# A change to a kernel

A Trainium2 kernel in raw Bass. Each change is traced through the code before it is run; then its result is given, and at the end why.

## The inputs

From the reference program:

~~~python
D_MODEL = 1024
BATCH = 1
SEQ = 256
DEPTH = 1
NSA_WIDTH = D_MODEL // 2
POOL_WIDTH = D_MODEL // 4
SGU_WIDTH = D_MODEL // 4
MIX_WIDTH = NSA_WIDTH + POOL_WIDTH + SGU_WIDTH
NSA_HEADS = 8
NSA_KV_GROUPS = 2
HEADS_PER_GROUP = NSA_HEADS // NSA_KV_GROUPS
HEAD_DIM = NSA_WIDTH // NSA_HEADS
KV_WIDTH = NSA_KV_GROUPS * HEAD_DIM
GATE_WIDTH = NSA_HEADS * 3
CMP_STRIDE = 16
CMP_LEN = 2 * CMP_STRIDE
CMP_HIDDEN = 2 * HEAD_DIM
SEL_BLOCK = 64
SEL_TOPK = 16
N_LOCAL_SEL = 2
SEL_RATIO = SEL_BLOCK // CMP_STRIDE
SEL_AGG = (1.0, 2.0, 2.0, 2.0, 1.0)
FORCE_SCORE = 1e9
WINDOW = 512
Q_BLOCK = 128
REL_BUCKETS = 32
REL_MAX_DIST = 1024
POOL_WINDOWS = (2, 4, 8, 16)
POOL_GROUPS = len(POOL_WINDOWS)
POOL_CH = POOL_WIDTH // POOL_GROUPS
SGU_GROUPS = 4
SGU_CH = SGU_WIDTH // SGU_GROUPS
SGU_CHUNK = 128
IN_WIDTHS = (NSA_WIDTH, KV_WIDTH, KV_WIDTH, KV_WIDTH, KV_WIDTH, KV_WIDTH, KV_WIDTH,
             GATE_WIDTH, POOL_WIDTH, SGU_WIDTH, SGU_WIDTH)
MEM_LEN = 256
def setup_inputs(seed=0):
    out = dict(first_inputs(seed))
    for name, value in second_inputs(seed + 1).items():
        if name != "x":
            out[name + "_2"] = value
    return out
def setup_inputs(seed=0):
    import zlib
    import numpy as np
    out = dict(_drawn_inputs(seed))
    spreads = {}
    factors = {'cmp_b1': 8.0,
     'cmp_b2': 8.0,
     'sgu_norm_b': 8.0,
     'conv_b': 6.794,
     'norm_mix_2': 5.807,
     'gdn_norm_2': 8.0,
     'dsa_q_norm_2': 8.0,
     'dsa_k_norm_2': 8.0,
     'conv_dw_b_2': 8.0,
     'conv_ln_g_2': 64.0,
     'conv_ln_b_2': 43.938,
     'norm_mem_2': 8.0,
     'norm_cross_2': 8.0,
     'xa_q_norm_2': 8.0,
     'xa_k_norm_2': 8.0,
     'norm_mlp_2': 15.185}
    for name, (base, spread) in spreads.items():
        noise = np.random.default_rng([zlib.crc32(name.encode()), seed]).standard_normal(out[name].shape)
        drawn = base * np.exp(spread * noise) if base else spread * noise
        out[name] = __import__('jax').numpy.asarray(drawn.astype(out[name].dtype))
    for name, factor in factors.items():
        out[name] = (out[name] * factor).astype(out[name].dtype)
    return out
~~~

## The kernel

This version passes the check below. Parts that the changes do not touch are left out, as marked.

~~~python
from contextlib import ExitStack
import numpy as np
# ... lines 3 to 8 stand in the diff
P = 128
SEQ = 256
TT = SEQ // P
D = 1024
KD = D // P
EPS = 1e-6
MASKED = -1e30
HEADS = 8
# ... lines 17 to 21 left out
NCMP = SEQ // CMP_STRIDE - 1
CMP_PAIRS = CMP_LEN // 2
MEM_HEADS = 4
FFN = ((11 * D // 4) // 128) * 128
FFN_PAIRS = FFN // P
# ... lines 27 to 31 left out
CHUNK = 64
# ... lines 33 to 38 left out
MLP_UNITS = 4 * D // 256
# ... lines 40 to 48 left out
def columns(spec):
    at, out = 0, {}
    for name, width in spec:
        out[name] = (at, at + width)
        at += width
    return out, at
PAR, NPAR = columns([
    ("gains", 8 * KD), ("cmp_pos", 2 * CMP_PAIRS), ("cmp_b1", 2), ("cmp_w2", 128), ("cmp_b2k", 1),
    ("cmp_b2v", 128), ("relb", HEADS), ("pool_w", 128), ("pool_scale", 2), ("sgu_g", 256), ("sgu_b", 256),
    ("sgu_wT", 512), ("sgu_bias", 256),
    ("conv_w", FFN_PAIRS * 6), ("conv_b", FFN_PAIRS * 2), ("gdn_conv", 48), ("a_log", 1), ("dt_bias", 1),
# ... lines 60 to 67 left out
GAIN = {n: i for i, n in enumerate(["mix", "memkv", "mem", "ffn", "mix2", "mem2", "cross", "mlp"])}
def shape_constants():
    c = np.zeros((P, NCON), np.float32)
    def put(name, a):
        lo, hi = CON[name]
        c[:a.shape[0], lo:hi] = a.reshape(a.shape[0], hi - lo)
# ... lines 74 to 88 left out
    for g, w in enumerate(POOL_WINDOWS):
# ... lines 90 to 98 left out
    return h
RING = 5
# ... lines 101 to 106 stand in the diff
STATS = [(n, t) for n in ("mix", "memkv", "out_post", "mem", "wo_post", "ffn", "down_post", "mix2", "mem2", "cross", "mlp") for t in range(TT)] + [
    ("sgu", t) for t in range(TT)]
NSTAT = len(STATS)
def plan():
    tiles = [("bias_row",), ("bias_cmp",)]
    def norm(stage):
        tiles.extend(("normT", stage, t, half) for t in range(TT) for half in range(2))
# ... lines 114 to 128 left out
    norm("ffn")
    tiles.extend(("up", j) for j in range(FFN_PAIRS))
# ... lines 131 to 144 left out
    tiles.extend((n, t) for n in ("kA", "vA", "kk", "qk") for t in range(TT))
# ... lines 146 to 163 left out
    norm("mlp")
    tiles.extend(("m1", j) for j in range(MLP_UNITS))
    units = ["q0", "q1", "kcvc", "ksvs", "kwvw", "gates", "pool", "u", "v", "cmp_w1k", "cmp_w1v"]
    for product in ("mk", "mv", "out", "mq", "wo"):
        units += [(product, c) for c in range(4)]
    for j in range(FFN_PAIRS + DOWN_LAG):
        if j < FFN_PAIRS:
            units.append(("up", j))
        if j >= DOWN_LAG and j % 2 == 1:
            units.append(("down", (j - DOWN_LAG) // 2))
    units += ["cq", "ck", "ab", "ug0", "ug1"] + [("qkv", i) for i in range(6)] + [("z", 0), ("z", 1)]
    units += [("xk", 0), ("xk", 1), ("xv", 0), ("xv", 1)] + [("out2", i) for i in range(4)]
    units += [("xq", 0), ("xq", 1), ("xwo", 0), ("xwo", 1)]
    for j in range(MLP_UNITS + MLP_LAG):
        if j < MLP_UNITS:
            units.append(("m1", j))
        if j >= MLP_LAG:
            units.append(("m2", j - MLP_LAG))
    fills = []
    for product in ("mv", "o", "out", "wo", "down", "xv", "out2", "xwo", "m2"):
        fills += [(product, i) for i in range(2 if product in ("o", "xv") else 4)]
    return tiles, units, fills
def block_kernel(nc, a, out):
    ctx = ExitStack()
    with ctx:
        def sb(name, shape):
            return ctx.enter_context(nc.sbuf_tensor(name, shape, F32))
        def sem(name):
            return ctx.enter_context(nc.semaphore(name))
        ring = sb("weight_ring", [P, RING, 2048])
        x = sb("x_res", [P, TT, D])
        xn = sb("x_normed", [P, TT, D])
        hT = sb("hT", [P, KD, SEQ])
        mixT = sb("mixT", [P, KD, SEQ])
        par = sb("par", [P, NPAR])
        con = sb("con", [P, NCON])
# ... lines 200 to 206 stand in the diff
        def parc(name):
            return par[:, PAR[name][0]:PAR[name][1]]
        def conc(name):
            return con[:, CON[name][0]:CON[name][1]]
        def cut(at, *shape):
            n = int(np.prod(shape))
            assert at + n <= ARENA
            v = arena[:, at:at + n]
            if len(shape) == 1:
# ... lines 216 to 221 stand in the diff
        ident = conc("ident")
        gains = parc("gains").rearrange("p (s k) -> p s k", k=KD)
        tiles, units, fills = plan()
        TILE = {n: i for i, n in enumerate(tiles)}
        UNIT = {n: i for i, n in enumerate(units)}
        FILL = {n: i for i, n in enumerate(fills)}
        tile_full = sem("tile_full")
        tile_read = [sem(f"tile_read{b}") for b in range(NB)]
        acc_full = sem("acc_full")
        acc_read = sem("acc_read")
        unit_loaded = [sem(f"unit_loaded{s}") for s in range(RING)]
        unit_spent = sem("unit_spent")
# ... lines 234 to 237 left out
        def drained(name):
            return tile_read[TILE[name] % NB], TILE[name] // NB + 1
        def reader(name):
            return tile_read[TILE[name] % NB]
        def acc(name):
            return accs[FILL[name] % 4]
        def acc_filled(name):
            return acc_full, FILL[name] + 1
        def acc_drained(name):
            return acc_read, FILL[name] + 1
        def weights(name, *shape):
            v = ring[:, UNIT[name] % RING, :]
# ... lines 250 to 255 stand in the diff
        consts_in = sem("consts_in")
        x_in = [sem(f"x_in{t}") for t in range(TT)]
# ... lines 258 to 280 left out
        gated = sem("ffn_gated")
# ... lines 282 to 314 left out
        conv_mix = sem("conv_mix_ready")
        o_mix = sem("gdn_mix_ready")
# ... lines 317 to 322 stand in the diff
        pairs = cut(3072, 2, GROUPS, SEQ)
        blocks = cut(4096, 2, CMP_PAIRS, GROUPS, NCMP)
# ... lines 325 to 342 left out
        kmT = cut(16384, KD, SEQ)
        vm = cut(18432, TT, D)
# ... lines 345 to 349 left out
        pool_d = cut(19552, 2, SEQ)
        qmT = cut(0, KD, SEQ)
# ... lines 352 to 360 stand in the diff
        dqT = cut(1024, 2, SEQ)
        dqiT = cut(1536, 2, SEQ)
# ... lines 363 to 396 left out
        xqT = cut(4096, XA_HEADS, SEQ)
        xq_sq = cut(5120, XA_HEADS, SEQ)
# ... lines 399 to 406 stand in the diff
            chunk2[f"xk{i}"] = (xkT[:, 2 * i:2 * i + 2, :], mixT[:, 2 * i:2 * i + 2, :], 1.0 / P, EPS, "xk_norm")
        for i in range(4):
# ... lines 409 to 414 left out
        ACROSS = {n: i for i, n in enumerate(chunk2)}
        STATI = {n: i for i, n in enumerate(STATS)}
# ... lines 417 to 419 left out
        hT_free = {"mix": None, "memkv": full(("v",)), "mem": acc_filled(("mv", 3)), "ffn": full(("mq", 3))}
        hT_free.update({"mix2": full(("up", FFN_PAIRS - 1)), "mem2": full(("z", 1)), "cross": acc_filled(("xv", 1)),
                        "mlp": full(("xq", 1))})
        LAST_OF_UNIT = {u: full((u,)) for u in ("q0", "q1", "kcvc", "ksvs", "kwvw", "gates", "pool", "u", "v")}
        LAST_OF_UNIT.update({"cmp_w1k": full(("cmp_h",)), "cmp_w1v": full(("cmp_h",))})
        LAST_OF_UNIT.update({u: full(u) for u in units if u in TILE})
        LAST_OF_UNIT.update({u: full((u,)) for u in ("cq", "ck", "ug0", "ug1")})
        LAST_OF_UNIT["ab"] = full(("widx",))
        spent = 0
        last_unit = {}
        for u in units:
            if isinstance(u, tuple) and u not in TILE:
                last_unit[u[0]] = u
        SPENT = {}
        for u in units:
            if u in LAST_OF_UNIT:
                continue
            product = u[0]
            if last_unit[product] == u:
                LAST_OF_UNIT[u] = acc_filled((product, 1 if product == "xv" else 3))
            else:
                spent += 1
                SPENT[u] = spent
                LAST_OF_UNIT[u] = (unit_spent, spent)
# ... lines 444 to 451 left out
        def source(u):
            at = {"q0": 0, "q1": 256, "kcvc": 512, "ksvs": 768, "kwvw": 1024, "gates": 1280, "pool": 1304,
                  "u": 1560, "v": 1816}
            if u in at:
                n = 24 if u == "gates" else 256
                return (KD, n), cols(w_in, at[u], n)
# ... lines 458 to 460 left out
            if u in at2:
                lo, n = at2[u]
                return (KD, n), cols(w_in2, lo, n)
            kind, i = u
            wide = {"mk": "w_mk", "mq": "w_mq"}
            tall = {"mv": "w_mv", "out": "w_out", "wo": "w_mo", "down": "w_down"}
            if kind in wide:
                return (KD, 256), cols(a[wide[kind]].rearrange("(k p) c -> p k c", p=P), 256 * i, 256)
            if kind in tall:
                return (2, D), rows(a[tall[kind]], i)
            if kind == "up":
                return (KD, 256), cols(w_up, 256 * i, 256)
            if kind == "qkv":
                return (KD, 256), cols(w_in2, 256 * i, 256)
            if kind == "z":
                return (KD, 256), cols(w_in2, 1536 + 256 * i, 256)
            if kind == "xk":
                return (KD, 256), cols(xa_wkv, 256 * i, 256)
            if kind == "xv":
                return (4, 512), xa_wkv[:, 4 * i:4 * i + 4, 512:1024]
            if kind == "xq":
                return (KD, 256), cols(a["xa_wq"].rearrange("(k p) c -> p k c", p=P), 256 * i, 256)
            if kind == "m1":
                return (KD, 256), cols(a["mlp_w1"].rearrange("(k p) c -> p k c", p=P), 256 * i, 256)
            return (2, D), rows(a[{"out2": "w_out2", "xwo": "xa_wo", "m2": "mlp_w2"}[kind]], i)
        block = ctx.enter_context(nc.Block())
        @block.sync
        def _(sp):
# ... lines 489 to 495 stand in the diff
            sp.dma_start(x[:, 1, :], a["x"][P:2 * P, :]).then_inc(x_in[1], 16)
            for u in units:
                load(u)
            for t in range(TT):
                sp.wait_ge(*acc_drained(("m2", 2 * t + 1)))
                sp.dma_start(out[P * t:P * t + P, :], x[:, t, :]).then_inc(out_done, 16)
            sp.wait_ge(out_done, 16 * TT)
        @block.gpsimd
        def _(pool):
            chain = [0]
            def link(ins):
                chain[0] += 1
                ins.then_inc(pool_chain, 1)
                pool.wait_ge(pool_chain, chain[0])
# ... lines 510 to 512 left out
            def rstd(name, halves, n=D):
# ... lines 514 to 518 left out
            def load_post_gain(n):
# ... lines 520 to 522 left out
                pool.dma_start(post_gain[:, :], bass.AP(tensor=g.tensor, offset=g.offset, ap=[[0, P], [1, D]])).then_inc(gain_in, 16)
# ... lines 524 to 540 left out
            for g, w in enumerate(POOL_WINDOWS):
                dst = spare[g]
                link(pool.tensor_tensor(dst[:, :, 16:272], src[:, :, 16:272], src[:, :, 16 - w // 2:272 - w // 2], ALU.add))
                half = slice(64 * (g % 2), 64 * (g % 2) + 64)
                link(pool.tensor_copy(pool_s[half, g // 2, :], dst[half, g // 2, 16:272]))
                src = dst
            link(pool.tensor_tensor(pool_s, pool_s, conc("inv_count").rearrange("p (c t) -> p c t", c=2), ALU.mult))
            pool.tensor_tensor(pool_d, pool_s, pool_a[:, :, 16:272], ALU.subtract).then_inc(pooled, 1)
# ... lines 549 to 554 left out
            for name in STATS:
                if name[0] in ("mem2", "cross", "mlp"):
# ... lines 557 to 559 left out
                if name in (("mem", 1), ("ffn", 1)):
# ... lines 561 to 565 left out
            for t in range(TT):
                pool.wait_ge(picked, t + 1)
                link(pool.tensor_scalar(dmask[t], idx_score[t], -3.2e38, 1.0, ALU.is_le, ALU.subtract))
# ... lines 569 to 580 left out
            for stage in ("cross", "mlp"):
                for t in range(TT):
                    rstd((stage, t), False)
        @block.scalar
        def _(act):
            chain = [0]
            def link(ins):
                chain[0] += 1
                ins.then_inc(act_chain, 1)
                act.wait_ge(act_chain, chain[0])
            def square(name, views):
                if STATI[name]:
                    act.wait_ge(squares, STATI[name])
                for j, v in enumerate(views):
                    ins = act.activation(junk[:, 0:v.shape[-1]], v, ACT.Square, accum_out=stat(name, j))
# ... lines 596 to 598 left out
            def drain(name, dst, src, func=ACT.Copy, **kw):
# ... lines 600 to 610 left out
            act.wait_ge(*full(("normT", "mix", 1, 1)))
# ... lines 612 to 617 left out
            for j, u in enumerate(("ksvs", "kwvw")):
                name = (u,)
                drain(name, keysT[:, j, :], bank(name)[:, 0:SEQ])
                act.activation(values[:, j, :, :], bank(name)[:, SEQ:512].rearrange("p (t d) -> p t d", t=TT),
                               ACT.Copy).then_inc(reader(name), 1)
# ... lines 623 to 652 left out
            for t in range(TT):
                for half in range(2):
                    f = ("mv", 2 * t + half)
                    act.wait_ge(*acc_filled(f))
                    act.activation(vm[:, t, 512 * half:512 * half + 512], acc(f)[:, :], ACT.Copy).then_inc(acc_read, 1)
            for i in range(2):
                f = ("o", i)
                act.wait_ge(*acc_filled(f))
                act.activation(mixT[:, 2 * i:2 * i + 2, :], acc(f)[:, :].rearrange("p (c t) -> p c t", c=2),
                               ACT.Copy).then_inc(acc_read, 1)
            def post_squares(product, stage):
                for t in range(TT):
                    act.wait_ge(*acc_filled((product, 2 * t + 1)))
                    square((stage, t), [acc((product, 2 * t + half))[:, :] for half in range(2)])
            def next_squares(stage, n_updates):
                for t in range(TT):
                    act.wait_ge(x_done, n_updates + t + 1)
                    square((stage, t), [x[:, t, :]])
# ... lines 671 to 675 left out
            for t in range(TT):
                for hp in range(2):
# ... lines 678 to 681 left out
                        ins = act.activation(mprobs[t][:, h, :], bank(("ms", t, hp))[:, SEQ * j:SEQ * j + SEQ], ACT.Exp,
                                             bias=msoft[:, t, 0, h:h + 1], accum_out=msoft[:, t, 1, h:h + 1])
# ... lines 684 to 691 stand in the diff
                name = ("up", j)
                act.wait_ge(*full(name))
                if j >= 3:
                    act.wait_ge(gated, j - 2)
                for g in range(2):
                    ins = act.activation(conv[j % 3][:, g, :], bank(name)[:, SEQ * g:SEQ * g + SEQ], ACT.Identity,
                                         scale=cw[:, j, g, 2:3], bias=cb[:, j, g:g + 1])
                ins.then_inc(tap2, 1)
            def gate_gelu(j):
                act.wait_ge(*drained(("up", j)))
                if j >= 2:
                    act.wait_ge(gated, j - 1)
# ... lines 704 to 710 stand in the diff
            next_squares("mix2", 4)
            def across_squares(tag):
                raw, sq = chunk2[tag][:2]
                act.activation(sq, raw, ACT.Square).then_inc(across_sq, 1)
# ... lines 715 to 722 left out
            act.activation(kidxT, bank(("ck",))[:, SEQ:512], ACT.Copy).then_inc(reader(("ck",)), 1)
# ... lines 724 to 731 left out
            act.activation(dv, bank(("dk",))[:, SEQ:SEQ + P].rearrange("p (t d) -> p t d", t=TT), ACT.Copy
# ... lines 733 to 737 left out
            def gdn_last_tap(i):
                name = ("qkv", i)
                act.wait_ge(*full(name))
                for c in range(2):
                    ins = act.activation(qkv[:, 2 * i + c, :], bank(name)[:, SEQ * c:SEQ * c + SEQ], ACT.Copy,
# ... lines 743 to 767 left out
            act.wait_ge(*full(("normT", "mix2", 1, 1)))
# ... lines 769 to 780 left out
            for t in range(TT):
                act.wait_ge(*acc_filled(("xv", t)))
                act.activation(xv[:, t, :], acc(("xv", t))[:, :], ACT.Copy).then_inc(acc_read, 1)
# ... lines 784 to 815 left out
            act.activation(conv_sq, conv_y, ACT.Square).then_inc(conv_sq_ready, 1)
# ... lines 817 to 833 left out
            def squares_of_sum(product, stage):
                for t in range(TT):
                    act.wait_ge(*acc_drained((product, 2 * t + 1)))
                    square((stage, t), [x[:, t, :]])
# ... lines 838 to 846 left out
            for t in range(TT):
                for hp in range(2):
# ... lines 849 to 852 left out
                        ins = act.activation(xprobs[t][:, h, :], bank(("xs", t, hp))[:, SEQ * j:SEQ * j + SEQ], ACT.Exp,
                                             bias=xsoft[:, t, 0, h:h + 1], accum_out=xsoft[:, t, 1, h:h + 1])
# ... lines 855 to 865 stand in the diff
            def link(ins):
                chain[0] += 1
                ins.then_inc(dve_chain, 1)
                dve.wait_ge(dve_chain, chain[0])
            def scale_rows(stage, src):
# ... lines 871 to 876 stand in the diff
                    dve.wait_ge(*free)
                for t in range(TT):
                    for half in range(2):
                        name = ("normT", stage, t, half)
                        dve.wait_ge(*full(name))
                        g = gains[:, GAIN[stage], 4 * half:4 * half + 4].unsqueeze(2).broadcast_to([P, 4, P])
# ... lines 883 to 888 stand in the diff
            dve.tensor_copy(cmp_bias, bank(("bias_cmp",))[:, 0:240].rearrange("p (t c h) -> p t h c", t=TT, c=NCMP)
                            ).then_inc(reader(("bias_cmp",)), 1)
# ... lines 891 to 907 left out
            for t in range(TT):
                dve.wait_ge(sgu_rstd, t + 1)
                link(dve.tensor_scalar(v_n[:, t, :], v_g[:, t, :], stat(("sgu", t)), stat(("sgu", t), 1),
                                       ALU.subtract, ALU.mult))
# ... lines 912 to 916 left out
            for j in range(4):
                rows_j = slice(32 * j, 32 * j + NCMP)
# ... lines 919 to 921 left out
            for t in range(TT):
# ... lines 923 to 925 left out
                for g in range(GROUPS):
                    name = ("cmp_s", t, g)
                    hs = slice(HG * g, HG * g + HG)
# ... lines 929 to 990 left out
            def post_norm(product, stage, n_gain):
                dve.wait_ge(gain_in, 16 * n_gain)
                for t in range(TT):
                    dve.wait_ge(rstd_ready, STATI[(stage, t)] + 1)
                    for half in range(2):
                        c = slice(512 * half, 512 * half + 512)
                        dve.scalar_tensor_tensor(out=xn[:, t, c], in0=acc((product, 2 * t + half))[:, :],
                                                 scalar=stat((stage, t)), in1=post_gain[:, c], op0=ALU.mult,
# ... lines 999 to 1018 left out
            for t in range(TT):
                for hp in range(2):
                    name = ("mpT", t, hp)
                    dve.wait_ge(*full(name))
# ... lines 1023 to 1028 stand in the diff
            cw = parc("conv_w").rearrange("p (j g w) -> p j g w", g=2, w=3)
            def taps(j):
                name = ("up", j)
                dve.wait_ge(tap2, j + 1)
                for s in (1, 2):
                    for g in range(2):
                        c = conv[j % 3][:, g, s:SEQ]
# ... lines 1036 to 1038 left out
                        link(ins)
                ins.then_inc(reader(name), 1)
            def gate_times_value(j):
# ... lines 1042 to 1051 stand in the diff
            scale_rows("mix2", lambda t: x[:, t, :])
            drain_norm("mix2")
            link(dve.memset(y_pad[:, :, 0:CONV_TAPS - 1], 0.0))
# ... lines 1055 to 1096 left out
            def topk_round(t, last):
# ... lines 1098 to 1100 left out
                if last:
# ... lines 1102 to 1111 left out
            while taps_left:
# ... lines 1113 to 1121 left out
            dve.tensor_tensor(by_chunk(last_less), by_chunk(dec)[:, :, CHUNK - 1:CHUNK].broadcast_to([4, NCHUNK, CHUNK]),
                              by_chunk(dec), ALU.subtract).then_inc(decay_sum, 1)
# ... lines 1124 to 1234 left out
            while taps31[0] < CONV_TAPS:
# ... lines 1236 to 1245 left out
            for n in range(NCHUNK):
                t, r = n // 2, slice(CHUNK * (n % 2), CHUNK * (n % 2) + CHUNK)
# ... lines 1248 to 1256 left out
                if n < NCHUNK - 1:
# ... lines 1258 to 1261 left out
                    else:
                        for h in range(GDN_HEADS):
                            at = CHUNK * n + CHUNK - 1
                            ins = dve.scalar_tensor_tensor(out=state[:, h, :], in0=state[:, h, :],
                                                           scalar=exp_decay[:, h, at:at + 1], in1=heads(name)[:, h, :],
# ... lines 1267 to 1273 left out
            def add_product(product):
                for t in range(TT):
                    for half in range(2):
                        f = (product, 2 * t + half)
                        c = slice(512 * half, 512 * half + 512)
                        dve.wait_ge(*acc_filled(f))
                        dve.tensor_tensor(x[:, t, c], acc(f)[:, :], x[:, t, c], ALU.add).then_inc(acc_read, 1)
# ... lines 1281 to 1298 left out
            for t in range(TT):
                for hp in range(2):
                    name = ("xpT", t, hp)
# ... lines 1302 to 1315 stand in the diff
            def open_tile(name):
                i = TILE[name]
                if i >= NB:
                    pe.wait_ge(tile_read[i % NB], i // NB)
                return banks[i % NB]
            def norm_T(stage, first):
                for t in range(TT):
                    pe.wait_ge(normed, first + t + 1)
                    for half in range(2):
                        ps = open_tile(("normT", stage, t, half))
                        for k in range(4):
                            c = P * (4 * half + k)
                            ins = pe.transpose(ps[:, P * k:P * k + P], xn[:, t, c:c + P], ident)
                        ins.then_inc(tile_full, 1)
            def wide(out, w, lo, n=P, src=None):
                for k in range(KD):
                    ins = pe.matmul(out, w[:, k, lo:lo + n], (hT if src is None else src)[:, k, :], start=(k == 0), stop=(k == KD - 1))
                return ins
            def tall(out, w, lo, n, t):
                for k in range(KD):
                    ins = pe.matmul(out, hT[:, k, P * t:P * t + P], w[:, k, lo:lo + n], start=(k == 0), stop=(k == KD - 1))
                return ins
            def pair_of_chunks(name, unit):
                ps = open_tile(name)
                pe.wait_ge(*loaded(unit))
# ... lines 1341 to 1346 stand in the diff
                for kk in range(nk):
                    for t in range(TT):
                        for half in range(2):
                            ins = pe.matmul(acc((product, 2 * t + half))[:, :], lhs(kk, t),
                                            w[:, kk, 512 * half:512 * half + 512], start=(first and kk == 0),
                                            stop=(last and kk == nk - 1))
                            if last and kk == nk - 1:
                                ins.then_inc(acc_full, 1)
                if not last:
                    ins.then_inc(unit_spent, 1)
# ... lines 1357 to 1359 left out
            def product(name, unit, src):
                open_product(name)
                for i in range(4):
                    product_unit(name, (unit, i), i == 0, i == 3, lambda kk, t: src[:, 2 * i + kk, P * t:P * t + P])
# ... lines 1364 to 1370 left out
            for t in range(TT):
                for c in range(NCMP):
                    lo = SEQ - 1 + P * t - (CMP_STRIDE * c + CMP_LEN - 1)
                    at = (t * NCMP + c) * HEADS
                    ins = pe.matmul(ps[:, at:at + HEADS], hots[0:REL_BUCKETS + 1, lo:lo + P], relb, start=True, stop=True)
            ins.then_inc(tile_full, 1)
            norm_T("mix", 0)
            for stage_tile in (("normT", "mix", t, half) for t in range(TT) for half in range(2)):
                pe.wait_ge(*drained(stage_tile))
            pair_of_chunks(("q0",), "q0")
            pair_of_chunks(("q1",), "q1")
            pair_of_chunks(("kcvc",), "kcvc")
            for u in ("ksvs", "kwvw"):
                ps = open_tile((u,))
                pe.wait_ge(*loaded(u))
                w = weights(u, KD, 256)
# ... lines 1387 to 1391 left out
            pe.wait_ge(*loaded("gates"))
            for t in range(TT):
                ins = tall(ps[:, 24 * t:24 * t + 24], weights("gates", KD, 24), 0, 24, t)
            ins.then_inc(tile_full, 1)
            pair_of_chunks(("pool",), "pool")
            pair_of_chunks(("u",), "u")
            ps = open_tile(("v",))
            pe.wait_ge(*loaded("v"))
            for t in range(TT):
                ins = tall(ps[:, SEQ * t:SEQ * t + SEQ], weights("v", KD, 256), 0, 256, t)
# ... lines 1402 to 1404 left out
            for kv, u in enumerate(("cmp_w1k", "cmp_w1v")):
                pe.wait_ge(*loaded(u))
                w = weights(u, CMP_PAIRS, P)
# ... lines 1408 to 1423 left out
            def head_rows(h):
                return slice(DK * (h // HG), DK * (h // HG) + DK)
# ... lines 1426 to 1451 left out
            for h in range(4):
                for t in range(TT):
                    at = SEQ * (h // 2) + P * t
# ... lines 1455 to 1458 left out
            for t in range(TT):
                for half in range(2):
                    pe.wait_ge(*drained(("normT", "memkv", t, half)))
            for c in range(4):
                pair_of_chunks(("mk", c), ("mk", c))
            product("mv", "mv", hT)
# ... lines 1465 to 1471 left out
            def probs_T(h):
                for t in range(TT):
                    pe.wait_ge(weighed, 1 + t * (HEADS + 1) + h + 1)
                    ps = open_tile(("pT", t, h))
                    for j in range(2):
                        for s in range(t + 1):
                            at = P * (j * (t + 1) + s)
                            ins = pe.transpose(ps[:, at:at + P], probs[t][h][:, j, P * s:P * s + P], ident)
                    ins.then_inc(tile_full, 1)
            def attend(h):
# ... lines 1482 to 1490 left out
                o = acc(f)[DK * (h % 2):DK * (h % 2) + DK, SEQ * (c % 2):SEQ * (c % 2) + SEQ]
# ... lines 1492 to 1495 left out
                r = slice(32 * (h % HG), 32 * (h % HG) + NCMP)
                return pe.matmul(o, cmp_v[r, DK * g:DK * g + DK], cmp_pT[r, g, :], start=False, stop=True)
            for h in range(HEADS + 1):
                if h < HEADS:
                    probs_T(h)
                if h >= 1:
                    attend(h - 1).then_inc(acc_full if (h - 1) % 4 == 3 else heads_done, 1)
# ... lines 1503 to 1508 left out
            for t in range(TT):
                for half in range(2):
                    pe.wait_ge(*drained(("normT", "mem", t, half)))
            for c in range(4):
                pair_of_chunks(("mq", c), ("mq", c))
# ... lines 1514 to 1525 left out
            for t in range(TT):
                for hp in range(2):
                    pe.wait_ge(weighed, TT * (HEADS + 1) + 2 * t + hp + 1)
                    ps = open_tile(("mpT", t, hp))
                    for j in range(2):
                        for s in range(TT):
                            at = P * (2 * j + s)
                            ins = pe.transpose(ps[:, at:at + P], mprobs[t][:, 2 * hp + j, P * s:P * s + P], ident)
# ... lines 1534 to 1543 left out
                                        mprobsT[:, c, s, :], start=(s == 0), stop=(s == TT - 1))
                ins.then_inc(tile_full, 1)
            for c in range(4):
# ... lines 1547 to 1564 stand in the diff
                        pe.wait_ge(*drained(("normT", stage, t, half)))
            def across_sum(tag):
                pe.wait_ge(across_sq, ACROSS[tag] + 1)
# ... lines 1568 to 1576 left out
            drained_norm("mix2")
            pair_of_chunks(("cq",), "cq")
            ps = open_tile(("ck",))
            pe.wait_ge(*loaded("ck"))
            w = weights("ck", KD, 192)
# ... lines 1582 to 1585 left out
            pe.wait_ge(*loaded("ab"))
            w = weights("ab", KD, 12)
# ... lines 1588 to 1593 left out
            pair_of_chunks(("ug0",), "ug0")
            pair_of_chunks(("ug1",), "ug1")
# ... lines 1596 to 1614 left out
            pair_of_chunks(("qkv", 0), ("qkv", 0))
            across_sum("dq")
            across_sum("dk")
            for t in range(TT):
                for par in range(2):
# ... lines 1620 to 1622 left out
                    r = slice(DK * par, DK * par + DK)
# ... lines 1624 to 1627 left out
            for i in range(1, 6):
                pair_of_chunks(("qkv", i), ("qkv", i))
            for i in range(2):
                pair_of_chunks(("z", i), ("z", i))
            norm_T("mem2", 10)
            drained_norm("mem2")
            for i in range(2):
                pair_of_chunks(("xk", i), ("xk", i))
            pe.wait_ge(acc_read, FILL[("xv", 0)])
            for i in range(2):
                pe.wait_ge(*loaded(("xv", i)))
                w = weights(("xv", i), 4, 512)
                for kk in range(4):
                    for t in range(TT):
                        ins = pe.matmul(acc(("xv", t))[:, :], hT[:, 4 * i + kk, P * t:P * t + P], w[:, kk, :],
                                        start=(i == 0 and kk == 0), stop=(i == 1 and kk == 3))
                        if i == 1 and kk == 3:
                            ins.then_inc(acc_full, 1)
                if i == 0:
                    ins.then_inc(unit_spent, 1)
# ... lines 1648 to 1659 left out
            for t in range(TT):
                pe.wait_ge(d_weighed, t + 1)
                for par in range(2):
                    ps = open_tile(("dpT", t, par))
                    for j in range(2):
                        for s in range(t + 1):
                            at = P * (j * (t + 1) + s)
# ... lines 1667 to 1682 left out
            for t in range(TT):
                for kind in range(4):
                    at = 16 * t + 4 * kind
# ... lines 1686 to 1749 left out
            for n in range(NCHUNK):
                t, lo = n // 2, CHUNK * (n % 2)
                r = slice(lo, lo + CHUNK)
# ... lines 1753 to 1780 left out
            drained_norm("cross")
            for i in range(2):
                pair_of_chunks(("xq", i), ("xq", i))
# ... lines 1784 to 1794 left out
            for t in range(TT):
                for hp in range(2):
                    pe.wait_ge(x_weighed, 2 * t + hp + 1)
                    ps = open_tile(("xpT", t, hp))
                    for j in range(2):
                        for s in range(TT):
                            at = P * (2 * j + s)
                            ins = pe.transpose(ps[:, at:at + P], xprobs[t][:, 2 * hp + j, P * s:P * s + P], ident)
# ... lines 1803 to 1815 left out
                pe.wait_ge(*drained(("xo", c)))
            open_product("xwo")
# ... lines 1818 to 1833 stand in the diff
        lo, hi = spec[name]
        v = np.asarray(v)
        c[:v.shape[0], lo:hi] = v.reshape(v.shape[0], hi - lo)
# ... lines 1837 to 1842 left out
def small_parameters(i):
# ... lines 1844 to 1846 left out
    both["gains"] = np.stack([by_partition(a(n), KD) for n in (
# ... lines 1848 to 1862 left out
    both["conv_w"] = a("conv_w")[0].reshape(3, 2, FFN_PAIRS, P).transpose(3, 2, 1, 0)
    both["conv_b"] = a("conv_b")[0].reshape(2, FFN_PAIRS, P).transpose(2, 1, 0)
# ... lines 1865 to 1880 left out
def kernel(**inputs):
# ... lines 1882 to 1885 left out
    q = w_in[:, :512].reshape(D, GROUPS, HG, DK).transpose(0, 2, 1, 3).reshape(D, 512)
    w_up = i["w_up"][0].reshape(D, 2, FFN_PAIRS, P).transpose(0, 2, 1, 3).reshape(D, 2 * FFN)
# ... lines 1888 to 1900 left out
    for n, v in arrays.items():
        v = np.ascontiguousarray(v)
        feed[f"in_{n}"] = v
        args[n] = nc.dram_tensor(f"in_{n}", v.shape, mybir.dt.from_np(v.dtype), kind="ExternalInput").ap()
    out = nc.dram_tensor("out_x", (SEQ, D), F32, kind="ExternalOutput").ap()
    block_kernel(nc, args, out)
    r = run_bass_kernel_spmd(nc, [feed], core_ids=[0])
    return r.results[0]["out_x"].reshape(1, SEQ, D)
~~~

## The check

Each version is built for the chip and then run in the instruction-level simulator with its race detector on. The run must end, and the outputs must be finite and agree with the reference within bounds. A version can fail by a data race, a semaphore race, a deadlock, NaN or inf, wrong values, a read of memory that it has not written, or a refusal by the build. The simulator fills memory that was never written with NaN and refuses most reads of bytes that still belong to an earlier tile.

## Change 1, to the kernel above

~~~diff
--- before.py
+++ after.py
@@ -3,6 +3,7 @@
 import concourse.bass as bass
 from concourse import mybir
 F32 = mybir.dt.float32
+F32R = mybir.dt.float32r
 ALU = mybir.AluOpType
 ACT = mybir.ActivationFunctionType
 AX = mybir.AxisListType.X
@@ -101,6 +102,9 @@
 DOWN_LAG = 2
 NB = 4
 ARENA = 24576
+SPLIT_PRODUCTS = ("up", "down", "m1", "m2")
+SPLIT_STAGES = ("ffn", "mlp")
+SPLIT_RING = 3
 TOPK_ROUNDS = DSA_TOPK // 8
 MLP_LAG = 2
 MEM_DIM = D // MEM_HEADS
@@ -200,7 +204,11 @@
         post_gain = sb("post_gain", [P, D])
         junk = sb("act_junk", [P, D])
         stats = sb("stats", [P, 2 * NSTAT])
-        arena = sb("arena", [P, ARENA])
+        with nc.sbuf_tensor("arena", [P, ARENA], F32) as arena:
+            pass
+        SPLIT_AT = 4096
+        sb("arena_below_split", [P, SPLIT_AT])
+        split = ctx.enter_context(nc.sbuf_tensor("split_operands", [P, ARENA - SPLIT_AT], F32R))
         banks = [ctx.enter_context(nc.psum_tensor(f"work{b}", [P, 512], F32)) for b in range(NB)]
         accs = [ctx.enter_context(nc.psum_tensor(f"acc{b}", [P, 512], F32)) for b in range(4)]
         bias_rows_dram = nc.dram_tensor("bias_rows_scratch", [HEADS, DIST_COLS], F32, kind="Internal").ap()
@@ -216,6 +224,12 @@
                 return v
             names = "abcd"[:len(shape)]
             return v.rearrange(f"p ({' '.join(names)}) -> p {' '.join(names)}", **dict(zip(names, shape)))
+        def cut_split(at, *shape):
+            n = int(np.prod(shape))
+            assert at >= SPLIT_AT and at + n <= ARENA
+            names = "abcd"[:len(shape)]
+            return split[:, at - SPLIT_AT:at - SPLIT_AT + n].rearrange(
+                f"p ({' '.join(names)}) -> p {' '.join(names)}", **dict(zip(names, shape)))
         def eps_col(v):
             k = CON["eps"][0] + EPS_VALUES.index(v)
             return con[:, k:k + 1]
@@ -250,6 +264,18 @@
             n = int(np.prod(shape))
             names = "abcd"[:len(shape)]
             return v[:, 0:n].rearrange(f"p ({' '.join(names)}) -> p {' '.join(names)}", **dict(zip(names, shape)))
+        split_units = [u for u in units if u[0] in SPLIT_PRODUCTS]
+        SPLIT = {u: i for i, u in enumerate(split_units)}
+        high_ready = sem("weights_high_ready")
+        low_ready = sem("weights_low_ready")
+        h_high = sem("h_high_ready")
+        h_low = sem("h_low_ready")
+        def split_before(name):
+            return SPLIT[name] - 1 if name in SPLIT else -1
+        def split_weights(name, *shape):
+            names = "abcd"[:len(shape)]
+            return split_ring[SPLIT[name] % SPLIT_RING].rearrange(
+                f"p s ({' '.join(names)}) -> p s {' '.join(names)}", **dict(zip(names, shape)))
         def loaded(name):
             return unit_loaded[UNIT[name] % RING], 16 * (UNIT[name] // RING + 1)
         params_in = sem("params_in")
@@ -317,6 +343,7 @@
         x_max = sem("cross_neg_max")
         x_weighed = sem("cross_probs_weighed")
         relu_sq = sem("mlp_squared")
+        relu_high = sem("mlp_square_high")
         mix_tail = sem("mix_tail_ready")
         qT = cut(0, 4, SEQ)
         toeplitz = cut(1024, HEADS, SEQ)
@@ -352,9 +379,12 @@
         mprobs = [cut(2048 + 1024 * t, MEM_HEADS, SEQ) for t in range(TT)]
         mprobsT = cut(4096, MEM_HEADS, TT, SEQ)
         msoft = cut(6144, TT, 3, MEM_HEADS)
-        conv = [cut(8192 + 512 * i, 2, SEQ) for i in range(3)]
-        act_g = [cut(9728 + 256 * i, SEQ) for i in range(2)]
-        prod = [cut(10240 + 256 * i, SEQ) for i in range(4)]
+        conv = [cut(0 + 512 * i, 2, SEQ) for i in range(3)]
+        act_g = [cut(1536 + 256 * i, SEQ) for i in range(2)]
+        prod = [cut(2048 + 256 * i, SEQ) for i in range(2)]
+        prod_s = [cut_split(4096 + 512 * i, 2, SEQ) for i in range(4)]
+        hT_s = cut_split(16384, 2, KD, SEQ)
+        split_ring = [cut_split(at, 2, 2048) for at in (12288, 20480, 8192)]
         cqT = cut(0, 2, SEQ)
         ckvT = cut(512, SEQ)
         kidxT = cut(768, SEQ)
@@ -399,8 +429,9 @@
         xsoft = cut(6144, TT, 2, XA_HEADS)
         xprobs = [cut(6656 + 1024 * t, XA_HEADS, SEQ) for t in range(TT)]
         xprobsT = cut(8704, XA_HEADS, TT, SEQ)
-        relu_h = [cut(10752 + 512 * i, 2, SEQ) for i in range(2)]
-        relu2 = [cut(11776 + 512 * i, 2, SEQ) for i in range(3)]
+        relu_h = [cut(0 + 512 * i, 2, SEQ) for i in range(2)]
+        relu2 = [cut(1024 + 512 * i, 2, SEQ) for i in range(2)]
+        relu2_s = [cut_split(4096 + 1024 * i, 2, 2, SEQ) for i in range(3)]
         chunk2 = {"dq": (dqT, dsq, 1.0, 64 * EPS, "dq_norm"),
                   "dk": (dkT, dsk, 1.0 / 64, EPS, "dk_norm")}
         for i in range(2):
@@ -489,7 +520,8 @@
             def load(u):
                 i = UNIT[u]
                 if i >= RING:
-                    sp.wait_ge(*LAST_OF_UNIT[units[i - RING]])
+                    held = units[i - RING]
+                    sp.wait_ge(*((low_ready, SPLIT[held] + 1) if held in SPLIT else LAST_OF_UNIT[held]))
                 shape, src = source(u)
                 sp.dma_start(weights(u, *shape), src).then_inc(unit_loaded[i % RING], 16)
             sp.dma_start(x[:, 0, :], a["x"][0:P, :]).then_inc(x_in[0], 16)
@@ -684,8 +716,26 @@
                     ins.then_inc(reader(("ms", t, hp)), 1)
             for c in range(4):
                 drain(("mo", c), mixT[:, 2 * c:2 * c + 2, :], halves(("mo", c))).then_inc(reader(("mo", c)), 1)
+            split_done = [0]
+            def high_parts(upto):
+                while split_done[0] < min(upto + 1, len(split_units)):
+                    i = split_done[0]
+                    u = split_units[i]
+                    act.wait_ge(*loaded(u))
+                    if i >= SPLIT_RING:
+                        act.wait_ge(*LAST_OF_UNIT[split_units[i - SPLIT_RING]])
+                    act.activation(split_ring[i % SPLIT_RING][:, 0, :], weights(u, 2048), ACT.Copy).then_inc(high_ready, 1)
+                    split_done[0] += 1
+            def high_rows(stage):
+                for t in range(TT):
+                    for half in range(2):
+                        act.wait_ge(*drained(("normT", stage, t, half)))
+                        act.activation(hT_s[:, 0, 4 * half:4 * half + 4, P * t:P * t + P],
+                                       hT[:, 4 * half:4 * half + 4, P * t:P * t + P], ACT.Copy).then_inc(h_high, 1)
+            high_parts(2)
             post_squares("wo", "wo_post")
             next_squares("ffn", 2)
+            high_rows("ffn")
             cw = parc("conv_w").rearrange("p (j g w) -> p j g w", g=2, w=3)
             cb = parc("conv_b").rearrange("p (j g) -> p j g", g=2)
             def last_tap(j):
@@ -704,7 +754,9 @@
                 act.activation(act_g[j % 2], conv[j % 3][:, 0, :], ACT.Gelu_apprx_tanh).then_inc(gate_act, 1)
             for j in range(FFN_PAIRS + 1):
                 if j < FFN_PAIRS:
+                    high_parts(SPLIT[("up", j)] + 2)
                     last_tap(j)
+                    high_parts(split_before(("up", j + 1)) + 2)
                 if j >= 1:
                     gate_gelu(j - 1)
             post_squares("down", "down_post")
@@ -855,11 +907,20 @@
                     ins.then_inc(reader(("xs", t, hp)), 1)
             for c in range(2):
                 drain(("xo", c), mixT[:, 2 * c:2 * c + 2, :], halves(("xo", c))).then_inc(reader(("xo", c)), 1)
+            high_parts(SPLIT[("m1", 0)] + 2)
             squares_of_sum("xwo", "mlp")
+            high_rows("mlp")
             for j in range(MLP_UNITS):
+                high_parts(SPLIT[("m1", j)] + 2)
                 if j >= 2:
                     act.wait_ge(relu_sq, j - 1)
                 drain(("m1", j), relu_h[j % 2], halves(("m1", j)), ACT.Relu).then_inc(reader(("m1", j)), 1)
+                act.wait_ge(*drained(("m1", j)))
+                if j >= 3:
+                    act.wait_ge(unit_spent, SPENT[("m2", j - 3)])
+                act.activation(relu2_s[j % 3][:, 0], relu_h[j % 2], ACT.Square).then_inc(relu_high, 1)
+                high_parts(split_before(("m1", j + 1)) + 2)
+            high_parts(len(split_units) - 1)
         @block.vector
         def _(dve):
             chain = [0]
@@ -871,6 +932,7 @@
                 for t in range(TT):
                     dve.wait_ge(rstd_ready, STATI[(stage, t)] + 1 - 0)
                     dve.tensor_scalar(xn[:, t, :], src(t), stat((stage, t)), None, ALU.mult).then_inc(normed, 1)
+            n_parts = [0]
             def drain_norm(stage):
                 free = hT_free[stage]
                 if free is not None:
@@ -883,6 +945,13 @@
                         dve.tensor_tensor(hT[:, 4 * half:4 * half + 4, P * t:P * t + P],
                                           bank(name)[:, :].rearrange("p (k t) -> p k t", k=4), g,
                                           ALU.mult).then_inc(reader(name), 1)
+                if stage in SPLIT_STAGES:
+                    for t in range(TT):
+                        for half in range(2):
+                            n_parts[0] += 1
+                            dve.wait_ge(h_high, n_parts[0])
+                            at = slice(4 * half, 4 * half + 4), slice(P * t, P * t + P)
+                            dve.tensor_tensor(hT_s[:, 1, *at], hT[:, *at], hT_s[:, 0, *at], ALU.subtract).then_inc(h_low, 1)
             dve.wait_ge(*full(("bias_row",)))
             dve.tensor_copy(bias_rows[0:HEADS, :], bank(("bias_row",))[0:HEADS, 0:384]).then_inc(reader(("bias_row",)), 1)
             dve.wait_ge(*full(("bias_cmp",)))
@@ -1023,6 +1092,15 @@
                     dve.tensor_copy(mprobsT[:, 2 * hp:2 * hp + 2, :, P * t:P * t + P],
                                     bank(name)[:, :].rearrange("p (h s t) -> p h s t", h=2, s=TT)
                                     ).then_inc(reader(name), 1)
+            split_done = [0]
+            def low_parts(upto):
+                while split_done[0] < min(upto + 1, len(split_units)):
+                    i = split_done[0]
+                    dve.wait_ge(high_ready, i + 1)
+                    dve.tensor_tensor(split_ring[i % SPLIT_RING][:, 1, :], weights(split_units[i], 2048),
+                                      split_ring[i % SPLIT_RING][:, 0, :], ALU.subtract).then_inc(low_ready, 1)
+                    split_done[0] += 1
+            low_parts(2)
             post_norm("wo", "wo_post", 2)
             scale_rows("ffn", lambda t: x[:, t, :])
             drain_norm("ffn")
@@ -1042,10 +1120,15 @@
                 dve.wait_ge(gate_act, j + 1)
                 if j >= 4:
                     dve.wait_ge(unit_spent, SPENT[("down", (j - 4) // 2)])
-                dve.tensor_tensor(prod[j % 4], act_g[j % 2], conv[j % 3][:, 1, :], ALU.mult).then_inc(gated, 1)
+                dve.tensor_tensor(prod_s[j % 4][:, 0, :], act_g[j % 2], conv[j % 3][:, 1, :], ALU.mult)
+                link(dve.tensor_tensor(prod[j % 2], act_g[j % 2], conv[j % 3][:, 1, :], ALU.mult))
+                dve.tensor_tensor(prod_s[j % 4][:, 1, :], prod[j % 2], prod_s[j % 4][:, 0, :], ALU.subtract
+                                  ).then_inc(gated, 1)
             for j in range(FFN_PAIRS + 1):
                 if j < FFN_PAIRS:
+                    low_parts(SPLIT[("up", j)] + 2)
                     taps(j)
+                    low_parts(split_before(("up", j + 1)) + 2)
                 if j >= 1:
                     gate_times_value(j - 1)
             post_norm("down", "down_post", 3)
@@ -1302,14 +1385,18 @@
                     dve.wait_ge(*full(name))
                     dve.tensor_copy(xprobsT[:, 2 * hp:2 * hp + 2, :, P * t:P * t + P],
                                     bank(name)[:, :].rearrange("p (h s t) -> p h s t", h=2, s=TT)).then_inc(reader(name), 1)
+            low_parts(SPLIT[("m1", 0)] + 2)
             add_product("xwo")
             scale_rows("mlp", lambda t: x[:, t, :])
             drain_norm("mlp")
             for j in range(MLP_UNITS):
+                low_parts(SPLIT[("m1", j)] + 2)
                 dve.wait_ge(*drained(("m1", j)))
-                if j >= 3:
-                    dve.wait_ge(unit_spent, SPENT[("m2", j - 3)])
-                dve.tensor_tensor(relu2[j % 3], relu_h[j % 2], relu_h[j % 2], ALU.mult).then_inc(relu_sq, 1)
+                link(dve.tensor_tensor(relu2[j % 2], relu_h[j % 2], relu_h[j % 2], ALU.mult))
+                dve.wait_ge(relu_high, j + 1)
+                dve.tensor_tensor(relu2_s[j % 3][:, 1], relu2[j % 2], relu2_s[j % 3][:, 0], ALU.subtract).then_inc(relu_sq, 1)
+                low_parts(split_before(("m1", j + 1)) + 2)
+            low_parts(len(split_units) - 1)
             add_product("m2")
         @block.tensor
         def _(pe):
@@ -1341,6 +1428,32 @@
                 w = weights(unit, KD, 256)
                 wide(ps[:, 0:SEQ], w, 0)
                 wide(ps[:, SEQ:512], w, P).then_inc(tile_full, 1)
+            def split_matmul(out, lhs, rhs, start, stop):
+                for n, (p, q) in enumerate(((0, 0), (0, 1), (1, 0))):
+                    ins = pe.matmul(out, lhs(p), rhs(q), start=(start and n == 0), stop=(stop and n == 2))
+                return ins
+            def split_pair(name):
+                ps = open_tile(name)
+                pe.wait_ge(low_ready, SPLIT[name] + 1)
+                w = split_weights(name, KD, 256)
+                for c in range(2):
+                    for k in range(KD):
+                        ins = split_matmul(ps[:, SEQ * c:SEQ * c + SEQ], lambda p: w[:, p, k, P * c:P * c + P],
+                                           lambda p: hT_s[:, p, k, :], k == 0, k == KD - 1)
+                ins.then_inc(tile_full, 1)
+            def split_product_unit(unit, first, last, lhs):
+                pe.wait_ge(low_ready, SPLIT[unit] + 1)
+                w = split_weights(unit, 2, D)
+                for kk in range(2):
+                    for t in range(TT):
+                        for half in range(2):
+                            ins = split_matmul(acc((unit[0], 2 * t + half))[:, :], lambda p: lhs(p, kk, t),
+                                               lambda p: w[:, p, kk, 512 * half:512 * half + 512], first and kk == 0,
+                                               last and kk == 1)
+                            if last and kk == 1:
+                                ins.then_inc(acc_full, 1)
+                if not last:
+                    ins.then_inc(unit_spent, 1)
             def product_unit(product, unit, first, last, lhs, nk=2):
                 pe.wait_ge(*loaded(unit))
                 w = weights(unit, nk, 2048 // nk)
@@ -1547,18 +1660,16 @@
                 pe.wait_ge(*drained(("mo", c)))
             product("wo", "wo", mixT)
             norm_T("ffn", 6)
-            for t in range(TT):
-                for half in range(2):
-                    pe.wait_ge(*drained(("normT", "ffn", t, half)))
+            pe.wait_ge(h_low, 4)
             open_product("down")
             for j in range(FFN_PAIRS + DOWN_LAG):
                 if j < FFN_PAIRS:
-                    pair_of_chunks(("up", j), ("up", j))
+                    split_pair(("up", j))
                 if j >= DOWN_LAG and j % 2 == 1:
                     i = (j - DOWN_LAG) // 2
                     pe.wait_ge(gated, 2 * i + 2)
-                    product_unit("down", ("down", i), i == 0, i == FFN_PAIRS // 2 - 1,
-                                 lambda kk, t: prod[(2 * i + kk) % 4][:, P * t:P * t + P])
+                    split_product_unit(("down", i), i == 0, i == FFN_PAIRS // 2 - 1,
+                                       lambda p, kk, t: prod_s[(2 * i + kk) % 4][:, p, P * t:P * t + P])
             def drained_norm(stage):
                 for t in range(TT):
                     for half in range(2):
@@ -1818,16 +1929,16 @@
             for i in range(2):
                 product_unit("xwo", ("xwo", i), i == 0, i == 1, lambda kk, t: mixT[:, 2 * i + kk, P * t:P * t + P])
             norm_T("mlp", 14)
-            drained_norm("mlp")
+            pe.wait_ge(h_low, 8)
             open_product("m2")
             for j in range(MLP_UNITS + MLP_LAG):
                 if j < MLP_UNITS:
-                    pair_of_chunks(("m1", j), ("m1", j))
+                    split_pair(("m1", j))
                 if j >= MLP_LAG:
                     i = j - MLP_LAG
                     pe.wait_ge(relu_sq, i + 1)
-                    product_unit("m2", ("m2", i), i == 0, i == MLP_UNITS - 1,
-                                 lambda kk, t: relu2[i % 3][:, kk, P * t:P * t + P])
+                    split_product_unit(("m2", i), i == 0, i == MLP_UNITS - 1,
+                                       lambda p, kk, t: relu2_s[i % 3][:, p, kk, P * t:P * t + P])
 def pack(n, spec, parts):
     c = np.zeros((P, n), np.float32)
     for name, v in parts.items():
~~~

### Trace

1. Hunks in order.
- `F32R`, `SPLIT_PRODUCTS`, `SPLIT_STAGES`, `SPLIT_RING = 3` are added.
- `arena` is allocated and released. `arena_below_split` (4096 columns) and `split_operands` (20480 columns, F32R) follow.
- `cut_split`, `split_weights`, `split_before`; semaphores `high_ready`, `low_ready`, `h_high`, `h_low`, `relu_high`.
- `conv`, `act_g`, `prod` move to 0..2560. New: `prod_s` 4096..6144, `hT_s` 16384..20480, `split_ring` at 12288, 20480, 8192.
- `relu_h` 0..1024, `relu2` 1024..2048, `relu2_s` 4096..7168.
- SP waits `low_ready` for split units.
- ACT gains `high_parts`, `high_rows` and a Square; DVE gains `low_parts` and the subtractions.
- PE: `split_pair`, `split_product_unit`, and `h_low` waits in place of the normT drain waits.

2. Space. 4096 + 20480 = 24576 columns, equal to ARENA, so the total does not grow. `arena` is released directly after allocation, so the replacements take its bytes if the allocator reuses the top. `cut_split` subtracts SPLIT_AT, consistent with that. If it did not reuse them, the views would be disjoint, which is harmless for values. Either way the aliases are coherent: no buffer is written through one view and read through the other.

3. Unit numbers. FFN = 2816, FFN_PAIRS = 22. SPLIT: up0..up3 = 0..3, down0 = 4, up4 = 5, up5 = 6, down1 = 7, up21 = 30, down9 = 31, down10 = 32. Then m1_0 = 33, m1_1 = 34, m1_2 = 35, m2_0 = 36, m1_3 = 37, m1_15 = 61, m2_14 = 63, m2_15 = 64. The string units "u", "q0" give a one-letter `u[0]`, which is no product name. Does the FFN loop split m1 weights too early, over stage-2 buffers? At j=21 the bound is 30+2 = 32, exactly down10. `split_before(("up", 22))` is -1, giving 1, a no-op. Closed.

4. Arena lifetimes, FFN. `high_parts(2)` writes the high halves of 12288..16384, 20480..24576 and 8192..12288, after both `mo` drains. Live memory-attention buffers are qmT 0..2048, mprobs 2048..4096, mprobsT 4096..6144, msoft, kmT 16384..18432 and vm 18432..20480. None overlap. Stage-1 readers on DVE precede the mpT copies, which PE's mo matmuls need, so the mo wait covers them. `hT_s` overwrites kmT and vm after `drained(("normT", "ffn", ...))`, whose transposes PE issues after its memory matmuls, and the skill's TensorE page states that matmuls complete in program order. `conv`, `act_g`, `prod` and `prod_s` are first written after `full(("up", 0))` or later. Some early buffer placements are left out and are not judged.

5. Arena lifetimes, MLP. `split_ring[2]` 8192..12288 crosses xprobs (up to 8704) and xprobsT 8704..10752. Is it written while PE reads them? Unit 35 is the first there, inside `high_parts(SPLIT[("m1", 0)] + 2)`, after both `xo` drains, so the transposes and xo matmuls are complete. relu2_s over xqT and xsoft is written later still. Closed.

6. Weight ring. SP reuses a slot after `low_ready` of its holder. DVE's low subtraction follows `high_ready`, which follows ACT's read, which follows `loaded(u)`. Both readers and the earlier DMA are therefore covered. Both unit shapes, 8 by 256 and 2 by 1024, fill 2048 columns, so `weights(u, 2048)` reads written bytes.

7. Split ring. ACT writes slot i%3 after `LAST_OF_UNIT[split_units[i-3]]`. Trip i=3 waits full(up0); i=7 waits unit 4 = down0, `unit_spent`; i=35 waits unit 32 = down10, `acc_filled(("down", 3))`. DVE's low half follows high_ready i+1, so that wait covers it too. PE waits `low_ready, SPLIT[name] + 1`, which implies both halves.

8. Deadlock in FFN? ACT j=2: bound 4, needs unit 1 = up1. j=3: bound 5, needs up2; after last_tap(3) bound 6, needs up3, already full. j=4: bound 7, needs down0. PE's down0 needs gated 2, low_ready 5 and the matmuls of up3. gate_times_value(1) is in DVE iteration 2 and gelu(1) in ACT iteration 2; unit 4's halves are made in iteration 2. All are earlier. In general down i is wanted at ACT j=2i+4, and its gated 2i+2 comes from iteration 2i+2. Last: j=20 needs unit 28 = down8, gated 18; j=21 needs up20. PE's down10 finally needs gated 22. No cycle.

9. Loads. The first three up loads are held by mq3, wo0 and wo1. ACT waits for up2's load before post_squares, while PE can run wo since mo is drained and the earlier accumulators are read. No cycle. Unit n's load needs low n-5, always an earlier trip.

10. Deadlock in MLP? ACT j=0 bound 35; j=1 bound 36, needs m1_0; j=2 bound 37, needs m1_1; j=3 bound 39, needs m2_0, which needs relu_sq 1 from DVE iteration 0, which needs relu_high 1 from ACT iteration 0. j=8: S=47, bound 49, needs unit 46 = m2_5, relu_sq 6, from iteration 5. j=15: bound 63, needs unit 60 = m2_12, relu_sq 13. The tail bound 64 needs m1_15. DVE mirrors this and waits only for ACT's same trip. No cycle. `high_parts(35)` before the xwo squares needs only finished units and loads held by xq1 or earlier.

11. DVE gate: `prod_s` high is written with no semaphore, then `prod` under `link`. Is the high part ready for the subtraction? The link waits on a later instruction of the same strict FIFO queue, and an intervening op lies between, which the skill's VectorE page measures as removing the stale read. `last_tap` similarly publishes both of its writes by its final increment. prod_s reuse waits `SPENT[("down", (j - 4) // 2)]`: j=4 waits down0, j=21 waits down8.

12. relu2_s: DVE lost its unit_spent wait. ACT waits `SPENT[("m2", j - 3)]` before the Square, and DVE waits `relu_high, j + 1` before its low write, so PE's old read is covered. The relu_h RAW on ACT is covered by `act.wait_ge(*drained(("m1", j)))`. relu_h rewrite waits relu_sq j-1; that increment follows DVE's multiply and DVE's wait on `relu_high`, which covers ACT's own Square.

13. hT. The low parts end with h_low 4 and later 8. PE waits for those counts, which follow h_high and the normT drains, so dropping the drain waits loses nothing. hT's rewrite for mix2 waits full(up21), after those reads. Each stage adds four to each counter; `n_parts` continues from 4 to 8.

14. Matmuls. Both operands are F32R, output is fp32 in PSUM, N is 256 or 512, within one bank. `split_matmul` starts only at n=0 of the first k and stops at n=2 of the last. The second group's start in the shared bank clears bits, not the first group's finished data, per the skill's PSUM page. Lambdas are called at once, so k and c are current. The products high·high, high·low, low·high leave out only low·low. Every F32R byte is written by ACT or DVE through an F32R output. The Trainium skill does not state float32r rounding; if the write rounds, the low part recovers the remainder. The ACT Square and DVE product may differ slightly, but low is taken against the stored high part, so the sum holds.

15. Builder forms: `weights(u, 2048)` makes the pattern "p (a) -> p a", a one-name group; `hT_s[:, 1, *at]` needs a recent Python. No printed line refuses either.

16. Weighing: no race, cycle or unwritten read was found. The riskiest access is DVE's write of the low half of relu2_s without its own PE wait, closed by `dve.wait_ge(relu_high, j + 1)` behind ACT's unit_spent wait. The residual risk is the build's treatment of F32R or of the aliases, and the precision. The forecast is a pass.

Verdict before the run: it passes the check (chance of passing: 80 in 100).

### Result

The version passed the check.

## Why change 1 passed

A near version deadlocked:

~~~text
DeadlockException: Deadlock detected!
simulate(): machine quiescent with 44 timeline(s) still parked — deadlock:
  core 0 I-2726: parked on SemWait { wait: SyncWait { sync_type: semaphore, id: 105, ant_name: Some("acc_full"), wait_mode: sem_ge_imm, wait_value: Some(29), wait_reg: None }, receive_overhead_ns: 7 }
  core 0 I-292: parked on SemWait { wait: SyncWait { sync_type: semaphore, id: 106, ant_name: Some("acc_read"), wait_mode: sem_ge_imm, wait_value: Some(30), wait_reg: None }, receive_overhead_ns: 0 }
[cut]
~~~

From that version to this one:

~~~diff
--- before.py
+++ after.py
@@ -921,4 +921,5 @@
                 act.activation(relu2_s[j % 3][:, 0], relu_h[j % 2], ACT.Square).then_inc(relu_high, 1)
                 high_parts(split_before(("m1", j + 1)) + 2)
+            high_parts(len(split_units) - 1)
         @block.vector
         def _(dve):
@@ -1396,4 +1397,5 @@
                 dve.tensor_tensor(relu2_s[j % 3][:, 1], relu2[j % 2], relu2_s[j % 3][:, 0], ALU.subtract).then_inc(relu_sq, 1)
                 low_parts(split_before(("m1", j + 1)) + 2)
+            low_parts(len(split_units) - 1)
             add_product("m2")
         @block.tensor
~~~

The easiest place to break is the last weight unit. The SPLIT numbers run from 0 to 64, with ("m1", 15) = 61, ("m2", 14) = 63 and ("m2", 15) = 64. In the last trip `high_parts(SPLIT[("m1", j)] + 2)` reaches 63. `split_before(("m1", j + 1))` is then -1, because ("m1", 16) is no unit, so that bound is 1 and adds nothing. `low_parts` has the same bounds.

Only `high_parts(len(split_units) - 1)` and `low_parts(len(split_units) - 1)` split unit 64. PE needs it: `pe.wait_ge(low_ready, SPLIT[unit] + 1)` asks for 65.

The near version lacks both tails, so low_ready stops at 64 and the last m2 product never starts. The fills before m2 number 28 and `acc_full` rises for m2 only in its last unit. Hence the message: one instruction is parked on acc_full 29, which is `acc_filled(("m2", 0))`, likely DVE's `add_product("m2")`. Another is parked on acc_read 30, which is `acc_drained(("m2", 1))`, SP's wait before storing x. The rule comes from the code: a counted wait needs that many increments.

The tails add no cycle. Unit 64 reuses the slot of unit 61, ("m1", 15), which is already full, and both calls come before DVE's `add_product("m2")`.

The trace in hindsight. Step 10 decided it: it reached bound 63 at j=15 and "The tail bound 64 needs m1_15", though it did not say that without the tail unit 64 is never split. Step 16 ranked the low half of relu2_s as riskiest instead.

Two statements are false. Step 4 puts `high_parts(2)` "after both `mo` drains": the loop `for c in range(4)` makes four `mo` drains, and the call follows all four, so the conclusion stands. Step 9: "Unit n's load needs low n-5". Units 33 to 37 wait for ("out2", 3), xq0, xq1, xwo0 and xwo1, and units 3 and 4 for wo2 and wo3. No cycle follows.

Step 2 rested on a guess about the allocator and step 4 on left-out placements. The result settles for this simulator run that the F32R operands, the aliases, the one-name rearrange and the precision are accepted; it says nothing of the chip.

To carry over. When a producer loop runs ahead of its consumer by a bound computed from the loop's own units, compare the last bound reached with the highest index the consumer waits for, including the lagged units after the last trip.
